# A change to a kernel

A Trainium2 kernel in Tile for eight cores. Each change is traced through the code before it is run; then its result is given, and at the end why.

## The inputs

From the reference program:

~~~python
D_MODEL = 1024
BATCH = 1
SEQ = 1024
DEPTH = 2
N_A = DEPTH // 2
N_B = DEPTH - N_A
LRU_WIDTH = D_MODEL
LRU_HEADS = 8
LRU_BLOCK = LRU_WIDTH // LRU_HEADS
LRU_CONV = 4
LRU_C = 8.0
N_HEADS = 8
HEAD_DIM = D_MODEL // N_HEADS
Q_BLOCK = 128
D_FF = 3 * D_MODEL
FFN_CONV = 3
DN_ALPHA = (2 * DEPTH) ** 0.25
DN_BETA = (8 * DEPTH) ** -0.25
LN_EPS = 1e-5
kernel_name = "yoco_rglru_stickbreak_convffn_deepnorm"
_drawn_inputs = setup_float32
def setup_float32(seed: int = 0) -> dict:
    key = jax.random.key(0)
    ks = jax.random.split(key, 24)
    f32 = jnp.float32
    def nrm(k, shape, fan_in, gain=1.0):
        return jax.random.normal(k, shape, f32) * (gain * fan_in ** -0.5)
    def small(k, shape):
        return 0.01 * jax.random.normal(k, shape, f32)
    W, HD = LRU_WIDTH, N_HEADS * HEAD_DIM
    u = jax.random.uniform(ks[8], (N_A, W), f32, minval=0.9, maxval=0.999)
    s = u ** (1.0 / LRU_C)
    lru_a_param = jnp.log(s) - jnp.log1p(-s)
    kv_w = jnp.concatenate([nrm(ks[11], (D_MODEL, HD), D_MODEL),
                            nrm(ks[12], (D_MODEL, HD), D_MODEL, DN_BETA)], axis=1)
    return {
        "x": jax.random.normal(ks[0], (BATCH, SEQ, D_MODEL), f32),
        "lru_w_in": nrm(ks[1], (N_A, D_MODEL, 2 * W), D_MODEL),
        "lru_b_in": small(ks[2], (N_A, 2 * W)),
        "lru_conv_w": nrm(ks[3], (N_A, LRU_CONV, W), LRU_CONV),
        "lru_conv_b": small(ks[4], (N_A, W)),
        "lru_w_gates": nrm(ks[5], (N_A, LRU_HEADS, LRU_BLOCK, 2 * LRU_BLOCK), LRU_BLOCK),
        "lru_b_gates": small(ks[6], (N_A, LRU_HEADS, 2 * LRU_BLOCK)),
        "lru_a_param": lru_a_param,
        "lru_w_out": nrm(ks[9], (N_A, W, D_MODEL), W, DN_BETA),
        "lru_b_out": small(ks[10], (N_A, D_MODEL)),
        "kv_w": kv_w,
        "attn_w_q": nrm(ks[13], (N_B, D_MODEL, HD), D_MODEL),
        "attn_w_out": nrm(ks[14], (N_B, HD, D_MODEL), HD, DN_BETA),
        "ffn_w_up": nrm(ks[15], (DEPTH, D_MODEL, 2 * D_FF), D_MODEL),
        "ffn_conv_w": nrm(ks[16], (DEPTH, FFN_CONV, 2 * D_FF), FFN_CONV),
        "ffn_conv_b": small(ks[17], (DEPTH, 2 * D_FF)),
        "ffn_w_down": nrm(ks[18], (DEPTH, D_FF, D_MODEL), D_FF, DN_BETA),
        "ln_g": 1.0 + small(ks[19], (DEPTH, 2, D_MODEL)),
        "ln_b": small(ks[20], (DEPTH, 2, D_MODEL)),
    }
def setup_float32(seed=0):
    import zlib
    import numpy as np
    out = dict(_drawn_inputs(seed))
    spreads = {}
    factors = {'lru_b_in': 4.072,
     'lru_conv_b': 4.596,
     'lru_b_gates': 62.106,
     'lru_b_out': 7.919,
     'ffn_conv_b': 8.0,
     'ln_g': 2.688,
     'ln_b': 2.768}
    for name, (base, spread) in spreads.items():
        noise = np.random.default_rng([zlib.crc32(name.encode()), seed]).standard_normal(out[name].shape)
        drawn = base * np.exp(spread * noise) if base else spread * noise
        out[name] = __import__('jax').numpy.asarray(drawn.astype(out[name].dtype))
    for name, factor in factors.items():
        out[name] = (out[name] * factor).astype(out[name].dtype)
    return out
def setup_inputs():
    return {k: jnp.asarray(v).astype(jnp.bfloat16) for k, v in setup_float32(0).items()}
~~~

## The kernel

This version passes the check below.

~~~python
from concourse import mybir
import concourse.bass as bass
from concourse.masks import make_identity
A = mybir.ActivationFunctionType
O = mybir.AluOpType
BF = mybir.dt.bfloat16
F32 = mybir.dt.float32
I32 = mybir.dt.int32
E = mybir.EngineType
GROUPS = [list(range(8))]
ALPHA = 4 ** 0.25
EPS = 1e-5
NH = 2
HT = 512
WT = 3
ON = 64
SCALE = 128 ** -0.5
def input_shard_spec():
    c = ("core_a", "core_b", "hbm")
    return {
        "lru_conv_w": (None, None, c),
        "lru_conv_b": (None, c),
        "lru_w_gates": (None, c, None, None),
        "lru_b_gates": (None, c, None),
        "lru_a_param": (None, c),
        "attn_w_q": (None, None, c),
    }
def kernel(tc, ins, outs):
    nc = tc.nc
    out = outs[0][0]
    x = ins["x"][0]
    V, S, T, P, SY = nc.vector, nc.scalar, nc.tensor, nc.gpsimd, nc.sync
    import contextlib
    with contextlib.ExitStack() as es:
        cp = es.enter_context(tc.sbuf_pool(name="const", bufs=1))
        wp = es.enter_context(tc.sbuf_pool(name="wts", bufs=1))
        ap = es.enter_context(tc.sbuf_pool(name="act", bufs=1))
        tp = es.enter_context(tc.sbuf_pool(name="tmp", bufs=2))
        ps = es.enter_context(tc.psum_pool(name="ps", bufs=1))
        pid = SY.partition_id()
        def psum(tag, bufs, shape, dt=F32):
            return ps.tile(shape, dt, name=tag, tag=tag, bufs=bufs)
        def mmt():
            return psum("mm", 4, [128, 512])
        def tps():
            return psum("tp", 2, [128, 8, 128], BF)
        es.enter_context(tc.manual_schedule(engines={E.PE, E.Activation, E.DVE, E.Pool}))
        def keep_warm(n):
            if n:
                pw = mmt()
                for _ in range(n):
                    T.matmul(pw[:], lhsT=ident[:], rhs=ident[:].unsqueeze(1).to_broadcast([128, 4, 128]), start=True, stop=True)
        ident = cp.tile([128, 128], BF, name="ident")
        make_identity(nc, ident[:])
        w_up, w_dn = [None, None], [None, None]
        def new_dn(l):
            w_dn[l] = [wp.tile([128, 8, 1024], BF, name=f"w_dn{l}{j}", tag=f"w_dn{j}") for j in range(3)]
        new_dn(0)
        xr = []
        def load_x(b):
            t = w_dn[0][1][:, b]
            SY.dma_start(out=t, in_=x[b * 128:(b + 1) * 128, :])
            xr.append(t)
        stgA = cp.tile([10, 128], BF, name="stgA")
        stgB = cp.tile([72, 128], BF, name="stgB")
        stg2 = cp.tile([8, 2, 384], BF, name="stg2")
        S.dma_start(out=stgA[2:6, :], in_=ins["lru_conv_w"][0])
        S.dma_start(out=stgA[6:7, :], in_=ins["lru_conv_b"][:, :])
        S.dma_start(out=stgA[7:9, :], in_=ins["lru_b_gates"][0, 0].rearrange("(h n) -> h n", h=2))
        S.dma_start(out=stgA[9:10, :], in_=ins["lru_a_param"][:, :])
        for b in range(4):
            load_x(b)
        SY.dma_start(out=stgA[0:2, :], in_=ins["lru_b_in"][0].rearrange("(h n) -> h n", h=2)[:, bass.ds(pid * 128, 128)])
        w_in = wp.tile([128, 8, 2, 128], BF, name="w_in", tag="w_in")
        win_v = ins["lru_w_in"][0].rearrange("(a p) (h n) -> p a h n", p=128, h=2)
        for a, b, h in ((0, 4, 1), (4, 8, 1), (0, 8, 0)):
            SY.dma_start(out=w_in[:, a:b, h, :], in_=win_v[:, a:b, h, bass.ds(pid * 128, 128)])
        wg = wp.tile([128, 256], BF, name="wg")
        P.dma_start(out=wg[:], in_=ins["lru_w_gates"][0, 0])
        P.dma_start(out=stgB[0:8, :], in_=ins["lru_b_out"][0].rearrange("(a n) -> a n", a=8))
        P.dma_start(out=stgB[8:40, :], in_=ins["ln_g"].rearrange("l i (a n) -> (l i a) n", a=8))
        P.dma_start(out=stgB[40:72, :], in_=ins["ln_b"].rearrange("l i (a n) -> (l i a) n", a=8))
        for b in range(4, 8):
            load_x(b)
        xo_r = ap.tile([128, 1024], BF, name="xo_r", tag="xr", bufs=4)
        for h in range(NH):
            SY.dma_start(out=xo_r[h * 64:(h + 1) * 64, :], in_=x[bass.ds(pid * 64 + h * 512, 64), :])
        SY.dma_start(out=stg2[0:6], in_=ins["ffn_conv_w"].rearrange("l k (h n) -> (l k) h n", h=2)[:, :, bass.ds(pid * 384, 384)])
        SY.dma_start(out=stg2[6:8], in_=ins["ffn_conv_b"].rearrange("l (h n) -> l h n", h=2)[:, :, bass.ds(pid * 384, 384)])
        flight = []
        DEP = mybir.DependencyInfo(mybir.DependencyClass.Sync, mybir.DependencyReason.DATA)
        def wload(dst, src, depth=3, after=None):
            d = SY.dma_start(out=dst, in_=src)
            if after is not None:
                tc.add_manual_dep(d.ins, after.ins.name, DEP, reason="load pacing")
            if len(flight) >= depth:
                tc.add_manual_dep(d.ins, flight[-depth].ins.name, DEP, reason="load pacing")
            flight.append(d)
        def load_k(dst, src, step, depth=3, aa=None, after=None):
            for a in aa or range(0, dst.shape[1], step):
                wload(dst[:, a:a + step], src[:, a:a + step], depth, after)
        w_out = wp.tile([128, 8, 1024], BF, name="w_out", tag="w_1k")
        load_k(w_out, ins["lru_w_out"][0].rearrange("(a p) n -> p a n", p=128), 1)
        def load_up(l, n=8, after=None):
            t = wp.tile([128, 8, 2, 384], BF, name=f"w_up{l}", tag="w_up")
            v = ins["ffn_w_up"][l].rearrange("(a p) (h n) -> p a h n", p=128, h=2)
            w_up[l] = t
            def piece(i, after=None):
                a, h = i // 2 * 2, i % 2
                wload(t[:, a:a + 2, h, :], v[:, a:a + 2, h, bass.ds(pid * 384, 384)], after=after)
            for i in range(n):
                piece(i)
            return piece
        def load_dn(l, j, **kw):
            load_k(w_dn[l][j], ins["ffn_w_down"][l].rearrange("(r j p) n -> j p r n", j=3, p=128)[j], 1, 3 + l, **kw)
        up_piece = load_up(0, 1)
        xT = [w_dn[0][2][:, h * 4:h * 4 + 4, :].rearrange("p a (b n) -> p (a b) n", b=2) for h in range(NH)]
        ones = cp.tile([128, 128], BF, name="ones")
        P.memset(ones[:], 1.0 / 1024)
        maskneg = cp.tile([128, 128], BF, name="maskneg")
        P.memset(maskneg[:], 0.0)
        P.affine_select(out=maskneg[:], in_=maskneg[:], pattern=[[-1, 128]], compare_op=O.is_gt,
                        fill=-1e30, base=0, channel_multiplier=1)
        zeros = cp.tile([128, 1], F32, name="zeros")
        tab = cp.tile([128, 1], F32, name="tab")
        P.memset(zeros[:], 0.0)
        xb = tp.tile([128, 3 + 1024], BF, name="xb", tag="pb")
        P.memset(xb[:, 0:3], 0.0)
        comm = {}
        def open_comm(bufs, n):
            cm = tc.collective(replica_groups=GROUPS, shared_outs=[b[:] for b in bufs], sems=n)
            comm["cm"], comm["cc"], comm["i"] = cm, cm.__enter__(), 0
        def close_comm():
            comm["cm"].__exit__(None, None, None)
        def exchange(dst, src, **kw):
            cc = comm["cc"]
            sem = cc.sems[comm["i"]]
            comm["i"] += 1
            n = cc.remote_dma_broadcast_einops(dst, src, remote_sem=sem, **kw)
            cc.wait_inc(sem, n, acquire=[dst])
        def table(func):
            S.activation(out=tab[:], in_=zeros[:], func=func)
        def transpose_x(b, eng):
            pt = [tps(), psum("mm", 4, [128, 8, 128], BF)] if eng is S else [tps()] * 2
            for a in range(8):
                T.transpose(pt[a // 4][:, a], xr[b][:, a * 128:(a + 1) * 128], ident[:])
            dst = xT[b // 4][:, :, (b % 4) * 128:(b % 4) * 128 + 128]
            V.tensor_copy(out=dst[:, 0:4], in_=pt[0][:, 0:4])
            (S.copy if eng is S else eng.tensor_copy)(out=dst[:, 4:8], in_=pt[1][:, 4:8])
        parA = cp.tile([128, 10], F32, name="parA")
        parB = cp.tile([128, 72], F32, name="parB")
        par2 = cp.tile([128, 6, 8], F32, name="par2")
        B_Y, B_X, CW, CB, BGI, BGR, APM = 0, 1, 2, 6, 7, 8, 9
        LG, LB = 8, 40
        def col(i, n=1):
            return parA[:, i:i + n]
        der = cp.tile([128, 8], F32, name="der")
        dg = tp.tile([128, 4, 128], BF, name="dg", tag="ge")
        def params_a():
            pt = tps()
            T.transpose(pt[:, 0, 0:10], stgA[:], ident[0:10, 0:10])
            V.tensor_copy(out=parA[:], in_=pt[:, 0, 0:10])
        def params_der():
            S.activation(out=der[:, 2:3], in_=col(APM), func=A.Softplus, scale=-1.0)
            V.tensor_scalar(out=der[:, 3:5], in0=parA[:, BGI:BGI + 2], scalar1=0.5, scalar2=None, op0=O.mult)
            for k in range(4):
                V.tensor_scalar(out=dg[:, k], in0=ident[:], scalar1=col(CW + k), scalar2=None, op0=O.mult)
            V.tensor_scalar(out=der[:, 1:2], in0=der[:, 2:3], scalar1=-4.0, scalar2=None, op0=O.mult)
        def params_b():
            pt = tps()
            T.transpose(pt[:, 0, 0:72], stgB[:], ident[0:72, 0:72])
            V.tensor_copy(out=parB[:], in_=pt[:, 0, 0:72])
            V.tensor_scalar(out=parB[:, LG:LG + 32], in0=parB[:, LG:LG + 32], scalar1=0.375, scalar2=None, op0=O.mult)
            pt = tps()
            for i in range(6):
                T.transpose(pt[:, 0, i * 8:i * 8 + 8], stg2[:, i // 3, (i % 3) * 128:(i % 3) * 128 + 128], ident[0:8, 0:8])
            V.tensor_copy(out=par2[:].rearrange("p a b -> p (a b)"), in_=pt[:, 0, 0:48])
        hs = tp.tile([128, 1024], F32, name="hs", tag="m_a", bufs=3)
        lru_src = [ap.tile([128, 8, ON], BF, name=f"lru_src{h}", tag=f"f_src{h}0") for h in range(NH)]
        L = [{}, {}]
        def lru_p(h, hh, ks=range(8)):
            if ks[0] == 0:
                L[h]["yx"[hh]] = mmt()
            p = L[h]["yx"[hh]]
            for k in ks:
                T.matmul(p[:], lhsT=w_in[:, k, hh], rhs=xT[h][:, k], start=(k == 0), stop=(k == 7))
        def lru_xb(h):
            S.activation(out=xb[:, 3 + h * HT:3 + (h + 1) * HT], in_=L[h]["x"][:], func=A.Identity, bias=col(B_X))
        def lru_conv(h):
            p = mmt()
            for k in range(4):
                T.matmul(p[:], lhsT=dg[:, k], rhs=xb[:, h * HT + k:h * HT + k + HT], start=(k == 0), stop=(k == 3))
            xc = tp.tile([128, HT], BF, name="xc", tag="ob", bufs=4)
            S.activation(out=xc[:], in_=p[:], func=A.Identity, bias=col(CB))
            L[h]["xc"] = xc
        def lru_gates(h):
            gr, gi = mmt(), mmt()
            T.matmul(gr[:], lhsT=wg[:, 128:256], rhs=L[h]["xc"][:], start=True, stop=True)
            T.matmul(gi[:], lhsT=wg[:, 0:128], rhs=L[h]["xc"][:], start=True, stop=True)
            L[h]["gr"], L[h]["gi"] = gr, gi
        def lru_tanh(h, g, b):
            t = tp.tile([128, HT], F32, name=f"t{g}", tag="acc", bufs=5)
            S.activation(out=t[:], in_=L[h]["g" + g][:], func=A.Tanh, bias=der[:, b:b + 1], scale=0.5)
            L[h]["t" + g] = t
        def lru_a(h):
            av = tp.tile([128, HT], F32, name="av", tag="acc", bufs=5)
            S.activation(out=av[:], in_=L[h]["tr"][:], func=A.Exp, bias=der[:, 1:2], scale=der[:, 1:2])
            L[h]["av"] = av
        def lru_a2(h):
            tr, av = (L[h][n] for n in ("tr", "av"))
            V.scalar_tensor_tensor(out=tr[:], in0=av[:], scalar=-1.0, in1=av[:], op0=O.mult, op1=O.mult)
            V.tensor_scalar(out=tr[:], in0=tr[:], scalar1=1.0, scalar2=0.0, op0=O.add, op1=O.max)
            L[h]["a2"] = tr
        def lru_gx(h):
            gx = tp.tile([128, HT], F32, name="gx", tag="wt", bufs=WT)
            V.scalar_tensor_tensor(out=gx[:], in0=L[h]["ti"][:], scalar=1.0, in1=L[h]["xc"][:], op0=O.add, op1=O.mult)
            L[h]["gx"] = gx
        def lru_sqrt(h):
            a2 = L[h]["a2"]
            S.activation(out=a2[:], in_=a2[:], func=A.Sqrt, scale=0.25)
            if h == 0:
                V.memset(a2[:, 0:1], 0.5)
        def lru_gelu(h):
            yg = tp.tile([128, HT], BF, name="yg", tag="ob", bufs=4)
            S.activation(out=yg[:], in_=L[h]["y"][:], func=A.Gelu_apprx_tanh, bias=col(B_Y))
            L[h]["yg"] = yg
        def lru_scan(h):
            a2, gx, yg = L[h]["a2"], L[h]["gx"], L[h]["yg"]
            V.tensor_tensor(out=gx[:], in0=gx[:], in1=a2[:], op=O.mult)
            hv = hs[:, h * HT:(h + 1) * HT]
            V.tensor_tensor_scan(out=hv, data0=L[h]["av"][:], data1=gx[:],
                                 initial=(0.0 if h == 0 else hs[:, HT - 1:HT]), op0=O.mult, op1=O.add)
            L[h]["last"] = V.tensor_tensor(out=lru_src[h][:].rearrange("p a b -> p (a b)"), in0=hv, in1=yg[:], op=O.mult)
            exchange(lru_dst[h][:], lru_src[h][:], rearrange="R p S f -> S p R f")
        MAGIC = 0x5F3759DF
        bias_t = {}
        def bias_tile(idx):
            if idx not in bias_t:
                bias_t[idx] = tp.tile([128, 8, ON], BF, name=f"lnb{idx}", tag="lnb")
                P.tensor_copy(out=bias_t[idx][:], in_=parB[:, LB + idx * 8:LB + idx * 8 + 8].unsqueeze(2).to_broadcast([128, 8, ON]))
            return bias_t[idx]
        class Norm:
            def __init__(self, pm, res, idx, nm):
                self.pm, self.res, self.idx, self.nm = pm, res, idx, nm
            def sums(self):
                self.yb = tp.tile([128, 8, ON], BF, name="yb")
                self.sq = tp.tile([128, 8, ON], BF, name="sq")
                yb, sq = self.yb, self.sq
                for g in range(2):
                    r = slice(g * 4, g * 4 + 4)
                    V.scalar_tensor_tensor(out=yb[:, r], in0=self.res[:, r], scalar=ALPHA, in1=self.pm[:, r], op0=O.mult, op1=O.add)
                    if g == 0:
                        S.activation(out=sq[:, 0:4], in_=yb[:, 0:4], func=A.Square)
                V.tensor_tensor(out=sq[:, 4:8], in0=yb[:, 4:8], in1=yb[:, 4:8], op=O.mult)
            def stats(self, tag="tp"):
                self.s1 = mmt() if tag == "mm" else psum("tp", 2, [128, 512])
                self.s2 = psum("tp", 2, [128, 512])
                for s, t in ((self.s1, self.yb), (self.s2, self.sq)):
                    for a in range(8):
                        T.matmul(s[:, 0:ON], lhsT=ones[:], rhs=t[:, a], start=(a == 0), stop=(a == 7))
                self.m2 = tp.tile([128, ON], F32, name="m2")
                S.activation(out=self.m2[:], in_=self.s1[:, 0:ON], func=A.Square)
            def root(self, mid=None):
                s1, s2, yb, idx = self.s1[:, 0:ON], self.s2[:, 0:ON], self.yb, self.idx
                m2 = self.m2
                xc = tp.tile([128, 8, ON], F32, name="xcen")
                def centre(a):
                    r = slice(2 * a, 2 * a + 2)
                    V.tensor_tensor(out=xc[:, r], in0=yb[:, r], in1=s1.unsqueeze(1).to_broadcast([128, 2, ON]), op=O.subtract)
                    for i in (2 * a, 2 * a + 1):
                        g = parB[:, LG + idx * 8 + i:LG + idx * 8 + i + 1]
                        if i % 2 == 0 or i == 3:
                            S.activation(out=xc[:, i], in_=xc[:, i], func=A.Copy, scale=g)
                        else:
                            P.tensor_scalar(out=xc[:, i], in0=xc[:, i], scalar1=g, scalar2=None, op0=O.mult)
                vv = tp.tile([128, ON], F32, name="vv")
                r0 = tp.tile([128, ON], I32, name="r0")
                rs = r0[:].bitcast(F32)
                t = tp.tile([128, ON], F32, name="t")
                centre(0)
                V.scalar_tensor_tensor(out=vv[:], in0=s2, scalar=EPS, in1=m2[:], op0=O.add, op1=O.subtract)
                centre(1)
                V.tensor_scalar(out=vv[:], in0=vv[:], scalar1=EPS, scalar2=None, op0=O.max)
                centre(2)
                V.tensor_scalar(out=r0[:], in0=vv[:].bitcast(I32), scalar1=-0.5, scalar2=float(MAGIC), op0=O.mult, op1=O.add)
                if mid:
                    mid()
                centre(3)
                V.tensor_tensor(out=t[:], in0=rs, in1=rs, op=O.mult)
                V.tensor_tensor(out=t[:], in0=t[:], in1=vv[:], op=O.mult)
                V.scalar_tensor_tensor(out=t[:], in0=t[:], scalar=-10.0 / 3, in1=t[:], op0=O.add, op1=O.mult)
                V.scalar_tensor_tensor(out=t[:], in0=t[:], scalar=5.0, in1=rs, op0=O.add, op1=O.mult)
                self.xc, self.t = xc, t
            def mul(self, sl):
                n = sl(self.xc).shape
                t = self.t[:].unsqueeze(1)
                if len(n) == 4:
                    t = t.unsqueeze(1)
                V.tensor_tensor(out=sl(self.sq), in0=sl(self.xc), in1=t.to_broadcast(list(n)), op=O.mult)
        gdst = {}
        def new_gdst(nm, ab):
            for h in range(NH):
                gdst[nm, h] = ap.tile([128, 8, 8, ON], BF, name=f"{nm}{h}", tag=f"xg{ab}{h}")
            return [gdst[nm, h] for h in range(NH)]
        def gather2(ln, h, pieces=1):
            xn = ap.tile([128, 8, ON], BF, name=f"xn{ln.nm}", tag="xn", bufs=4)
            dst = gdst[ln.nm[:2], h]
            bt = bias_tile(ln.idx)
            n = 8 // pieces
            for c in range(pieces):
                r = slice(c * n, c * n + n)
                ln.mul(lambda t: t[:, r])
                ln.last = V.tensor_tensor(out=xn[:, r], in0=ln.sq[:, r], in1=bt[:, r], op=O.add)
                exchange(dst[:, r], xn[:, r], repeat="R p a f -> S p a R f")
            return xn
        class Two:
            def __init__(self):
                self.t = [mmt().rearrange("p (a f) -> p a f", a=8) for _ in range(2)]
            def __getitem__(self, k):
                a = k[1]
                if isinstance(a, int):
                    return self.t[a // 4][:, a % 4]
                return self.t[a.start // 4][:, 0:4]
        def proj_out(w, src, nk, bias=None):
            pm = psum("acc", 2, [128, 8, ON])
            for a in range(8):
                for k in range(nk):
                    T.matmul(pm[:, a], lhsT=w[:, k, a * 128:(a + 1) * 128], rhs=src(k), start=(k == 0),
                             stop=(k == nk - 1 and bias is None))
                if bias is not None:
                    T.matmul(pm[:, a], lhsT=bias, rhs=ident[0:72, a:a + 1].to_broadcast([72, ON]), start=False, stop=True)
            return pm
        ffn_h = {}
        def cw(l, k, hh, j):
            return par2[:, hh * 3 + j, l * 3 + k:l * 3 + k + 1]
        def cb(l, hh, j):
            return par2[:, hh * 3 + j, 6 + l:7 + l]
        def f_bufs(l):
            return [[ap.tile([128, 8, ON], BF, name=f"f_dst{l}{h}{j}", tag=f"f_dst{h}{j}") for j in range(3)] for h in range(NH)]
        class Up:
            def __init__(self, l, h, j, xg, fdst):
                self.a = (l, h, j, xg, fdst)
                self.pu, self.ob = [None, None], [None, None]
            def mm(self, hh, ks=range(8)):
                l, h, j, xg, fdst = self.a
                if ks[0] == 0:
                    self.pu[hh] = mmt()
                pu = self.pu[hh]
                for k in ks:
                    T.matmul(pu[:], lhsT=w_up[l][:, k, hh, j * 128:(j + 1) * 128], rhs=xg[:, k], start=(k == 0), stop=(k == 7))
            def conv(self, hh):
                l, h, j, xg, fdst = self.a
                pu = self.pu[hh]
                w = [cw(l, k, hh, j) for k in range(3)]
                acc = tp.tile([128, HT + 2], F32, name="acc_f", tag="acc", bufs=5)
                n = HT if h else HT + 2
                if h == 0:
                    V.memset(acc[:, HT:], 0.0)
                S.activation(out=acc[:, 0:HT], in_=pu[:], func=A.Identity, bias=cb(l, hh, j), scale=w[2])
                V.scalar_tensor_tensor(out=acc[:, 2:n], in0=pu[:, 0:n - 2], scalar=w[0], in1=acc[:, 2:n], op0=O.mult, op1=O.add)
                m = min(n, HT + 1)
                V.scalar_tensor_tensor(out=acc[:, 1:m], in0=pu[:, 0:m - 1], scalar=w[1], in1=acc[:, 1:m], op0=O.mult, op1=O.add)
                if h == 0:
                    ffn_h[l, hh, j] = ap.tile([128, 2], F32, name=f"hist{l}{hh}{j}")
                    P.tensor_copy(out=ffn_h[l, hh, j][:], in_=acc[:, HT:])
                else:
                    V.tensor_tensor(out=acc[:, 0:2], in0=acc[:, 0:2], in1=ffn_h[l, hh, j][:], op=O.add)
                self.ob[hh] = acc
            def post(self):
                l, h, j, xg, fdst = self.a
                src = ap.tile([128, 8, ON], BF, name=f"f_src{l}{h}{j}", tag=f"f_src{h}{j}")
                ge = tp.tile([128, HT], BF, name="ge")
                S.activation(out=ge[:], in_=self.ob[0][:, 0:HT], func=A.Gelu_apprx_tanh)
                eng = V if (h, j) == (1, 2) else P
                eng.tensor_tensor(out=src[:].rearrange("p a b -> p (a b)"), in0=ge[:], in1=self.ob[1][:, 0:HT], op=O.mult)
                exchange(fdst[h][j][:], src[:], rearrange="R p S f -> S p R f")
            def rest(self):
                self.conv(0)
                self.conv(1)
                self.post()
            def all(self):
                self.mm(0)
                self.mm(1)
                self.rest()
        def down(l, dst, js, pm=None, aa=range(8), two=False):
            first = pm is None
            if first:
                pm = Two() if two else psum("acc", 2, [128, 8, ON])
            for a in aa:
                for j in js:
                    for R in range(8):
                        T.matmul(pm[:, a], lhsT=w_dn[l][j][:, R, a * 128:(a + 1) * 128], rhs=dst[j][:, R],
                                 start=(first and a in ((0, 4) if two else (0,)) and j == 0 and R == 0), stop=(j == 2 and R == 7), skip_group_check=True)
            return pm
        QTT = ap.tile([128, 2, HT], BF, name="QTT", tag="xr", bufs=4)
        QT = [QTT[:, h] for h in range(NH)]
        KT = ap.tile([128, 1024], BF, name="KT", tag="xr", bufs=4)
        VV = ap.tile([128, 8, 128], BF, name="VV", tag="xr", bufs=4)
        open_p = {}
        def att_p(key, w, dst, xg, ks=range(8)):
            if ks[0] == 0:
                open_p[key] = mmt()
            p = open_p[key]
            for k in ks:
                T.matmul(p[:], lhsT=w(k), rhs=xg[:, k], start=(k == 0), stop=(k == 7))
            if ks[-1] == 7:
                S.copy(out=dst, in_=p[:])
        def att_k(h, xg, ks=range(8)):
            att_p(("k", h), lambda k: w_kv[:, k, 0], KT[:, h * HT:(h + 1) * HT], xg, ks)
        def att_q(h, xg, ks=range(8)):
            att_p(("q", h), lambda k: w_q[:, k], QT[h], xg, ks)
        def att_v(h, xg, ts=range(4)):
            if ts[0] == 0:
                open_p["v", h] = mmt()
            pv = open_p["v", h]
            for t in ts:
                for k in range(8):
                    T.matmul(pv[:, t * 128:(t + 1) * 128], lhsT=xg[:, k, 2 * t:2 * t + 2, :], rhs=w_kv[:, k, 1],
                             start=(k == 0), stop=(k == 7))
            if ts[-1] == 3:
                S.copy(out=VV[:, h * 4:h * 4 + 4].rearrange("p a b -> p (a b)"), in_=pv[:])
        att = {}
        def att_z(i):
            h, qi = i // 4, i % 4
            kv = (i + 1) * 128
            qT = QT[h][:, qi * 128:(qi + 1) * 128]
            m = tp.tile([128, 1024], F32, name="m_a", tag="m_a", bufs=3)
            for c0 in reversed(range(0, kv, 512)):
                c1 = min(c0 + 512, kv)
                pz = mmt()
                if c1 == kv:
                    d0 = kv - 128
                    T.matmul(pz[:, d0 - c0:c1 - c0], lhsT=ident[:], rhs=maskneg[:], start=True, stop=False)
                    T.matmul(pz[:, d0 - c0:c1 - c0], lhsT=qT, rhs=KT[:, d0:c1], start=False, stop=True)
                    if d0 > c0:
                        T.matmul(pz[:, 0:d0 - c0], lhsT=qT, rhs=KT[:, c0:d0], start=True, stop=True)
                else:
                    T.matmul(pz[:], lhsT=qT, rhs=KT[:, c0:c1], start=True, stop=True)
                S.activation(out=m[:, c0:c1], in_=pz[:, 0:c1 - c0], func=A.Sigmoid, scale=-SCALE)
            att[i] = m
        def att_s(i, c0, c1, sub):
            kv = (i + 1) * 128
            if c1 == kv:
                pb = tp.tile([128, 1032], F32, name="pb", tag="pb")
                wt = tp.tile([128, 1024], BF, name="wt", tag="wt", bufs=WT)
                att[i] = (att[i], pb, wt)
                V.memset(pb[:, kv:kv + 1], 1.0)
            m, pb, wt = att[i]
            V.tensor_tensor_scan(out=pb[:, c0:c1][:, ::-1], data0=m[:, c0:c1][:, ::-1], data1=zeros[:, 0:1].to_broadcast([128, c1 - c0]),
                                 initial=(1.0 if c1 == kv else pb[:, c1:c1 + 1]), op0=O.mult, op1=O.add)
            if sub is not None:
                att_d(i, c0, c1, sub)
        def att_d(i, c0, c1, sub):
            m, pb, wt = att[i]
            sub.tensor_tensor(out=wt[:, c0:c1], in0=pb[:, c0 + 1:c1 + 1], in1=pb[:, c0:c1], op=O.subtract)
        def att_t(i, t0=0, t1=None):
            n = i + 1
            t1 = n if t1 is None else t1
            if t1 == n:
                att["T", i] = tp.tile([128, 8, 128], BF, name="wT")
            pt = tps()
            for t in range(t0, t1):
                T.transpose(pt[:, t], att[i][2][:, t * 128:(t + 1) * 128], ident[:])
            S.copy(out=att["T", i][:, t0:t1], in_=pt[:, t0:t1])
        def att_o(i, po):
            qi = i % 4
            pof = po[:].rearrange("p a b -> p (a b)")
            for t in reversed(range(i + 1)):
                T.matmul(pof[:, qi * 128:(qi + 1) * 128], lhsT=VV[:, t], rhs=att["T", i][:, t], start=(t == i), stop=(t == 0))
        def att_send(h, po):
            src = ap.tile([128, 8, ON], BF, name=f"at_src{h}", tag=f"f_src{h}1")
            att["send"] = S.copy(out=src[:], in_=po[:])
            exchange(at_dst[h][:], src[:], rearrange="R p S f -> S p R f")
        lru_dst = [ap.tile([128, 8, ON], BF, name=f"lru_dst{h}") for h in range(NH)]
        xa, xb_g = new_gdst("xa", "A"), new_gdst("xb", "B")
        fdst = f_bufs(0)
        at_dst = [ap.tile([128, 8, ON], BF, name="at_dst0"), lru_dst[0]]
        open_comm(lru_dst + xa + fdst[0] + fdst[1] + xb_g + at_dst[:1], 16)
        keep_warm(8)
        for b in range(4):
            transpose_x(b, S)
            if b < 3:
                keep_warm(1)
            if b == 1:
                params_a()
        params_der()
        lru_p(0, 1)
        lru_xb(0)
        table(A.Tanh)
        lru_p(0, 0, range(4))
        lru_conv(0)
        transpose_x(4, V)
        transpose_x(5, V)
        lru_gates(0)
        lru_p(0, 0, range(4, 8))
        lru_tanh(0, "r", 4)
        lru_a(0)
        lru_tanh(0, "i", 3)
        lru_a2(0)
        transpose_x(6, V)
        lru_gx(0)
        lru_sqrt(0)
        transpose_x(7, S)
        lru_gelu(0)
        keep_warm(4)
        lru_scan(0)
        for i in range(1, 8):
            up_piece(i, L[0]["last"])
        load_dn(0, 0, aa=range(4))
        lru_p(1, 1)
        lru_xb(1)
        params_b()
        pt = tps()
        for a in range(8):
            T.transpose(pt[:, a], xo_r[:, a * 128:(a + 1) * 128], ident[:])
        xoT = ap.tile([128, 8, 128], BF, name="xoT", tag="xr", bufs=4)
        V.tensor_copy(out=xoT[:], in_=pt[:])
        bias_tile(0)
        lru_conv(1)
        lru_p(1, 0, range(4))
        lru_gates(1)
        res = [xoT[:, :, h * 64:(h + 1) * 64] for h in range(NH)]
        pm = proj_out(w_out, lambda k: lru_dst[0][:, k, :], 8, bias=stgB[:])
        lru_tanh(1, "r", 4)
        lru_tanh(1, "i", 3)
        table(A.Exp)
        lru_p(1, 0, range(4, 8))
        lru_gx(1)
        n0 = Norm(pm, res[0], 0, "xa0")
        n0.sums()
        n0.stats()
        n0.root()
        res[0] = gather2(n0, 0, 2)
        load_dn(0, 0, aa=range(4, 8), after=n0.last)
        load_dn(0, 1)
        load_dn(0, 2)
        w_q = wp.tile([128, 8, 128], BF, name="w_q")
        load_k(w_q, ins["attn_w_q"][0].rearrange("(a p) n -> p a n", p=128), 4)
        w_kv = wp.tile([128, 8, 2, 128], BF, name="w_kv", tag="w_in")
        kv_v = ins["kv_w"].rearrange("(a p) (h n) -> p a h n", p=128, h=2)
        for h in range(2):
            for a in (0, 4):
                wload(w_kv[:, a:a + 4, h, :], kv_v[:, a:a + 4, h, bass.ds(pid * 128, 128)])
        w_o = wp.tile([128, 8, 1024], BF, name="w_o", tag="w_1k")
        load_k(w_o, ins["attn_w_out"][0].rearrange("(a p) n -> p a n", p=128), 1)
        load_up(1)
        lru_a(1)
        lru_a2(1)
        lru_sqrt(1)
        lru_gelu(1)
        lru_scan(1)
        keep_warm(20)
        bias_tile(1)
        def up(l, h, j):
            return Up(l, h, j, (xc_g if l else xa)[h], fdst)
        u00, u01 = up(0, 0, 0), up(0, 0, 1)
        u00.mm(0)
        u00.conv(0)
        u00.mm(1)
        pm = proj_out(w_out, lambda k: lru_dst[1][:, k, :], 8, bias=stgB[:])
        n1 = Norm(pm, res[1], 0, "xa1")
        n1.sums()
        u01.mm(0, range(4))
        n1.stats()
        n1.root()
        u01.mm(0, range(4, 8))
        res[1] = gather2(n1, 1, 2)
        u00.conv(1)
        u00.post()
        u01.mm(1)
        u01.rest()
        up(0, 0, 2).all()
        up(0, 1, 0).all()
        pm = down(0, fdst[0], (0, 1))
        down(0, fdst[0], (2,), pm)
        n0 = Norm(pm, res[0], 1, "xb0")
        n0.sums()
        u11, u12 = up(0, 1, 1), up(0, 1, 2)
        u11.mm(0, range(4))
        n0.stats()
        n0.root()
        u11.mm(0, range(4, 8))
        u11.mm(1)
        res[0] = gather2(n0, 0)
        bias_tile(2)
        u11.rest()
        u12.all()
        table(A.Sigmoid)
        pm = down(0, fdst[1], (0,), two=True)
        att_k(0, xb_g[0])
        down(0, fdst[1], (1,), pm)
        down(0, fdst[1], (2,), pm)
        n1 = Norm(pm, res[1], 1, "xb1")
        n1.sums()
        att_q(0, xb_g[0], range(4))
        n1.stats()
        n1.root(lambda: att_q(0, xb_g[0], range(4, 8)))
        att_v(0, xb_g[0], range(2))
        res[1] = gather2(n1, 1, 2)
        for i in range(4):
            att_z(i)
        att_v(0, xb_g[0], range(2, 4))
        for i in range(4):
            att_s(i, 0, i * 128 + 128, P if i < 3 else V)
        po = psum("acc", 2, [128, 8, ON])
        keep_warm(3)
        att_t(0)
        keep_warm(1)
        att_t(1)
        att_o(0, po)
        keep_warm(1)
        att_o(1, po)
        keep_warm(3)
        att_t(2)
        att_k(1, xb_g[1], range(2))
        att_t(3)
        att_o(2, po)
        att_k(1, xb_g[1], range(2, 5))
        att_o(3, po)
        att_send(0, po)
        att_k(1, xb_g[1], range(5, 8))
        att_q(1, xb_g[1])
        close_comm()
        new_dn(1)
        load_dn(1, 0, aa=range(4), after=n1.last)
        load_dn(1, 0, aa=range(4, 8), after=att["send"])
        load_dn(1, 1, aa=range(5), after=att["send"])
        xc_g = new_gdst("xc", "A")
        open_comm(at_dst[1:] + xc_g[:1], 3)
        pm = proj_out(w_o, lambda k: at_dst[0][:, k, :], 8)
        n0 = Norm(pm, res[0], 2, "xc0")
        n0.sums()
        n0.stats("mm")
        n0.root()
        res[0] = gather2(n0, 0, 2)
        load_dn(1, 1, aa=range(5, 8), after=n0.last)
        load_dn(1, 2, after=n0.last)
        att_z(4)
        att_z(5)
        att_z(6)
        att_s(4, 512, 640, P)
        att_s(4, 0, 512, P)
        att_v(1, xb_g[1])
        att_z(7)
        po = psum("acc", 2, [128, 8, ON])
        fdst = f_bufs(1)
        u00, u01, u02 = (up(1, 0, j) for j in range(3))
        u00.mm(0, range(4))
        att_t(4)
        table(A.Gelu_apprx_tanh)
        att_s(5, 512, 768, P)
        att_s(5, 0, 512, P)
        att_s(6, 512, 896, P)
        att_s(6, 0, 512, P)
        att_s(7, 512, 1024, P)
        att_s(7, 0, 512, V)
        att_o(4, po)
        u00.mm(0, range(4, 8))
        att_t(5)
        u00.mm(1, range(4))
        att_o(5, po)
        u00.conv(0)
        att_t(6)
        u00.mm(1, range(4, 8))
        att_t(7, 4, 8)
        att_o(6, po)
        att_t(7, 0, 4)
        u01.mm(0, range(4))
        att_o(7, po)
        att_send(1, po)
        close_comm()
        fin = [ap.tile([128, 8, 512], BF, name=f"fin{h}", tag=f"xgB{h}") for h in range(NH)]
        open_comm(xc_g[1:] + fdst[0] + fdst[1] + fin, 12)
        u00.conv(1)
        u00.post()
        u01.mm(0, range(4, 8))
        u01.conv(0)
        u01.mm(1, range(4))
        pm = proj_out(w_o, lambda k: at_dst[1][:, k, :], 8)
        n1 = Norm(pm, res[1], 2, "xc1")
        n1.sums()
        u01.mm(1, range(4, 8))
        n1.stats()
        n1.root()
        res[1] = gather2(n1, 1, 2)
        u01.conv(1)
        u01.post()
        u02.all()
        pm0 = down(1, fdst[0], (0,))
        up(1, 1, 0).all()
        up(1, 1, 1).all()
        down(1, fdst[0], (1,), pm0)
        u12 = up(1, 1, 2)
        u12.all()
        down(1, fdst[0], (2,), pm0)
        bias_tile(3)
        def norm2(h, pm):
            return Norm(pm, res[h], 3, f"xd{h}")
        def rows(h, n):
            xn = ap.tile([128, 8, ON], BF, name=f"xn{n.nm}", tag="xn", bufs=4)
            frt = ap.tile([128, 512], BF, name=f"fr{h}", tag="xr", bufs=4)
            xw = xn[:].rearrange("p (v u) f -> p v u f", u=2)
            xv = xn[:].rearrange("p (v u) f -> p v (u f)", u=2)
            sq, bt = (t[:].rearrange("p (u v) f -> p v u f", u=2) for t in (n.sq, bias_tile(3)))
            for c in range(2):
                n.mul(lambda t: t[:].rearrange("p (u v) f -> p v u f", u=2)[:, 2 * c:2 * c + 2])
                V.tensor_tensor(out=xw[:, 2 * c:2 * c + 2], in0=sq[:, 2 * c:2 * c + 2], in1=bt[:, 2 * c:2 * c + 2], op=O.add)
            yield
            for c in range(2):
                pt = tps()
                for v in range(2):
                    T.transpose(pt[:, v], xv[:, 2 * c + v], ident[:])
                fc = frt[:, c * 256:c * 256 + 256]
                if c == 0:
                    S.copy(out=fc, in_=pt[:, 0:2].rearrange("p a b -> p (a b)"))
                else:
                    V.tensor_copy(out=fc, in_=pt[:, 0:2].rearrange("p a b -> p (a b)"))
                send_out(h, frt, c)
            yield
        def send_out(h, frt, c):
            cs = slice(c * 256, c * 256 + 256)
            exchange(fin[h][:, :, cs], frt[:, cs], repeat="R p c -> S p R c")
            for u in range(2):
                o = u * 512 + c * 256
                SY.dma_start(out=out[h * HT:(h + 1) * HT, o:o + 256].rearrange("(s f) c -> f s c", s=8),
                             in_=fin[h][u * 64:(u + 1) * 64, :, cs])
        n0 = norm2(0, pm0)
        n0.sums()
        pm = down(1, fdst[1], (0,), two=True)
        n0.stats()
        n0.root()
        down(1, fdst[1], (1,), pm)
        down(1, fdst[1], (2,), pm, aa=range(2))
        r0 = rows(0, n0)
        next(r0)
        next(r0)
        down(1, fdst[1], (2,), pm, aa=range(2, 8))
        n1 = norm2(1, pm)
        n1.sums()
        n1.stats()
        n1.root()
        r1 = rows(1, n1)
        next(r1)
        next(r1)
        close_comm()
~~~

## The check

Each version is built for the chip and then run in the instruction-level simulator with its race detector on. The run must end, and the outputs must be finite and agree with the reference within bounds. A version can fail by a data race, a semaphore race, a deadlock, NaN or inf, wrong values, a read of memory that it has not written, or a refusal by the build. The simulator fills memory that was never written with NaN and refuses most reads of bytes that still belong to an earlier tile. Tile gives a tile its slot at its first write; tiles of one tag take their slots in the order in which the code first writes them, while other ready work may be reordered; a deadlock over slots is found when the kernel is built.

## Change 1, to the kernel above

~~~diff
--- before.py
+++ after.py
@@ -588,38 +588,31 @@
         table(A.Sigmoid)
         pm = down(0, fdst[1], (0,), two=True)
         att_k(0, xb_g[0])
-        down(0, fdst[1], (1,), pm)
+        att_q(0, xb_g[0])
+        down(0, fdst[1], (1,), pm, aa=range(3))
+        att_z(0)
+        att_z(1)
+        down(0, fdst[1], (1,), pm, aa=range(3, 6))
+        att_z(2)
+        down(0, fdst[1], (1,), pm, aa=range(6, 8))
+        att_z(3)
+        for i in range(4):
+            att_s(i, 0, i * 128 + 128, P if i < 3 else V)
         down(0, fdst[1], (2,), pm)
         n1 = Norm(pm, res[1], 1, "xb1")
         n1.sums()
-        att_q(0, xb_g[0], range(4))
+        att_v(0, xb_g[0], range(2))
         n1.stats()
-        n1.root(lambda: att_q(0, xb_g[0], range(4, 8)))
-        att_v(0, xb_g[0], range(2))
+        n1.root(lambda: att_v(0, xb_g[0], range(2, 4)))
+        po = psum("acc", 2, [128, 8, ON])
+        att_t(0)
+        att_t(1)
+        att_t(2)
+        att_t(3)
+        for i in range(4):
+            att_o(i, po)
+        att_send(0, po)
         res[1] = gather2(n1, 1, 2)
-        for i in range(4):
-            att_z(i)
-        att_v(0, xb_g[0], range(2, 4))
-        for i in range(4):
-            att_s(i, 0, i * 128 + 128, P if i < 3 else V)
-        po = psum("acc", 2, [128, 8, ON])
-        keep_warm(3)
-        att_t(0)
-        keep_warm(1)
-        att_t(1)
-        att_o(0, po)
-        keep_warm(1)
-        att_o(1, po)
-        keep_warm(3)
-        att_t(2)
-        att_k(1, xb_g[1], range(2))
-        att_t(3)
-        att_o(2, po)
-        att_k(1, xb_g[1], range(2, 5))
-        att_o(3, po)
-        att_send(0, po)
-        att_k(1, xb_g[1], range(5, 8))
-        att_q(1, xb_g[1])
         close_comm()
         new_dn(1)
         load_dn(1, 0, aa=range(4), after=n1.last)
@@ -630,17 +623,20 @@
         pm = proj_out(w_o, lambda k: at_dst[0][:, k, :], 8)
         n0 = Norm(pm, res[0], 2, "xc0")
         n0.sums()
+        att_k(1, xb_g[1], range(4))
         n0.stats("mm")
-        n0.root()
+        n0.root(lambda: att_k(1, xb_g[1], range(4, 8)))
+        att_q(1, xb_g[1])
         res[0] = gather2(n0, 0, 2)
         load_dn(1, 1, aa=range(5, 8), after=n0.last)
         load_dn(1, 2, after=n0.last)
+        att_v(1, xb_g[1], range(2))
         att_z(4)
         att_z(5)
+        att_v(1, xb_g[1], range(2, 4))
         att_z(6)
         att_s(4, 512, 640, P)
         att_s(4, 0, 512, P)
-        att_v(1, xb_g[1])
         att_z(7)
         po = psum("acc", 2, [128, 8, ON])
         fdst = f_bufs(1)
~~~

### Trace

1. The diff, hunk by hunk.
- Hunk 1: `att_q(0)` whole, `att_z(0..3)` and `att_s(0..3)` move inside the `two=True` group of `down(0, fdst[1], ...)`; `att_v(0)` moves around `n1.stats()`; `att_t(0..3)` now run in a row before all `att_o`; `att_send(0)` comes before `gather2(n1, 1, 2)`; `keep_warm`, `att_k(1)`, `att_q(1)` leave. Tags: "mm" (4), "tp" (2), "acc" in PSUM (2), "m_a" (3), "pb", "wt" (3), "wT", `xn`, exchange semaphores.
- Hunk 2: `att_k(1)` and `att_q(1)` move around `n0.stats("mm")`. Tag "mm", `KT`, `QT[1]`.
- Hunk 2, end: `att_v(1)` splits around `att_z(4)`, `att_z(5)`. Tag "mm", `VV`.

2. The ordering in force. `tc.manual_schedule(engines={E.PE, E.Activation, E.DVE, E.Pool})` is entered; its body is not printed. By its name, each of the four engines runs in code order. The Trainium skill, page "PSUM — Partial Sum Buffer", states that the ScalarE, VectorE and GpSimdE queues are strict FIFO and that matmuls start and complete in program order. A tile that needs a slot whose release stands later on the same engine can therefore never be written.

3. Tag "mm" in hunk 1. `Two()` takes two of the four slots, first written by `down(0, fdst[1], (0,), two=True)` at a=0 and a=4, and holds them until `n1.sums()`. Does the moved work ever need three more at once? `att_k(0)` takes slot three, freed by `S.copy(out=dst, in_=p[:])`. `att_q(0)` takes slot four, freed likewise. `att_z(i)` for i=0..3 has kv = 128, 256, 384, 512, so `range(0, kv, 512)` yields only c0=0: one `pz` each, freed by the Sigmoid that follows it on ScalarE. Two slots rotate, and `pv` of `att_v(0)` comes after the sums.

4. PSUM written-bits of the interleaved groups. The `pz` tiles are separate live tiles from the two `Two` tiles, each [128, 512] fp32, one 2 KiB bank. Their `start=True` matmuls clear their own bank only, so the partial sums of `pm` survive. In `att_o`, i=0..3 write columns 0:128 to 384:512 of `po`, each group ending at `stop=(t == 0)` before the next `start`; only bits are cleared, the data stays.

5. Tag "m_a", `bufs=3`. `att_z(0..2)` take the three slots (`hs` is dead after `lru_scan(1)`). The Sigmoid of `att_z(3)` on ScalarE waits for m0, whose only reader is the scan in `att_s(0)` on VectorE. That scan needs the Sigmoid of z0, already issued, and a "pb" slot. Nothing on VectorE stands between that depends on z3. This wait resolves.

6. Tags "pb" (pool default 2) and "wt" (`WT = 3`) in `att_s`. pb0, pb1 take the slots; `V.memset(pb[:, kv:kv + 1], 1.0)` for i=2 waits for the Pool subtract of i=0, for i=3 for that of i=1; both can run. wt0, wt1, wt2 are written on Pool. wt3 is written by `sub.tensor_tensor(out=wt[:, c0:c1], ...)` with `sub = V`, and needs a fourth slot. wt0 is released only when `T.transpose(pt[:, t], att[i][2][:, ...])` of `att_t(0)` has run on TensorE.

7. What now stands before `att_t(0)` on TensorE? In the old order `n1.sums()`, `n1.stats()` and `gather2` came before `att_s`, so nothing between `att_s(3)` and `att_t(0)` needed VectorE. In the new order TensorE runs `down(0, fdst[1], (2,), pm)`, `att_v(0, range(2))`, then the `n1.stats()` matmuls `T.matmul(s[:, 0:ON], lhsT=ones[:], rhs=t[:, a], ...)` reading `yb` and `sq`, then `att_v(0, range(2, 4))`, then `att_t(0)`. `yb` is written by `V.scalar_tensor_tensor(out=yb[:, r], ...)` in `n1.sums()`, which on VectorE follows the write of wt3. The chain: wt3 write (VectorE) needs a slot → `att_t(0)` transposes (TensorE) → behind the stats matmuls → need `yb` → behind the wt3 write. wt1 and wt2 are freed later still, by `att_t(1)` and `att_t(2)`. With code order kept per engine, this is a cycle.

8. Tag "wT". `tp.tile([128, 8, 128], BF, name="wT")` gives no `bufs`, and `tp` has `bufs=2`. The old order kept at most two live: t0, t1, o0, o1, t2, t3, o2, o3. The new order is t0, t1, t2, t3, then o0..o3. The copy `S.copy(out=att["T", i][:, t0:t1], in_=pt[:, t0:t1])` for i=2 waits for wT0, read only by `att_o(0)` on TensorE, which follows the transposes of `att_t(3)`. Can those run? Their `pt` needs a "tp" slot: pt0 and pt1 take the slots after `s1`, `s2` are read in `root`; pt2 takes that of pt0 after copy 0; pt3 takes that of pt1 after copy 1, which has wT1. So the t3 transposes run, `att_o(0)` follows with wT0 and `VV` (its copy precedes `att_t(0)` on ScalarE), wT0 is freed, copy 2 proceeds, and `att_o(1)` frees wT1 for copy 3. No cycle arises here.

9. Exchanges. The first comm still holds 16: `att_send(0)` now takes index 13 and the two pieces of `gather2` 14 and 15. `att_k(1)` and `att_q(1)` read `xb_g[1]` after `close_comm()`, once `wait_inc(..., acquire=[dst])` has covered it, as `att_v(1)` already did.

10. Tag "mm" in hunk 2. `att_k(1, range(4))` opens one tile, `s1` a second; the key tile is freed in `mid`, `s1` after `centre(3)`, `att_q(1)` takes a third. Then `pv` stays open over `att_z(4)` (c0=512, 0) and `att_z(5)`, leaving three rotating slots, each freed by a Sigmoid before the `VV` copy. `QT[1]` and `KT[:, 512:]` are written before `att_z(4)`, `VV[:, 4:8]` before `att_o(4)`.

11. Weighing. Steps 3 to 5 and 8 to 10 close. Step 7 gives a slot cycle on tag "wt" across VectorE and TensorE that holds on every schedule keeping code order on those engines; only a reordering under `manual_schedule` would break it. A deadlock over slots is found at build, ahead of any run-time fault. The forecast is a deadlock.

Verdict before the run: it deadlocks (chance of passing: 6 in 100).

### Result

The version deadlocked.

~~~text
concourse.bass_interp.DeadlockException: Deadlock detected!
Tile wt_1445 (needed by I-1448, InstTensorTensor from kernel.py::455) is waiting for a slot of tag 'wt' (without tag= or offset=, a tile's tag is its name) of pool 'tmp' (bufs=3); all of that tag's slots are held by wt_1430, wt_1435, wt_1440.
If the tiles on a line above must be live at the same time, raise bufs= for their tag or give some of them another tag.
Core 0, ins I-1515, InstTensorScalarPtr from kernel.py::251 deadlocked waiting for instruction I-1448, InstTensorTensor from kernel.py::455 to start in instruction I-1515
Core 0, ins I-1516, InstActivation from kernel.py::253 deadlocked waiting for instruction I-1515, InstTensorScalarPtr from kernel.py::251 to complete in instruction I-1516
Core 0, ins I-1517, InstTensorScalarPtr from kernel.py::251 deadlocked waiting for instruction I-1515, InstTensorScalarPtr from kernel.py::251 to start in instruction I-1517
Core 0, ins I-1518, InstTensorTensor from kernel.py::254 deadlocked waiting for instruction I-1517, InstTensorScalarPtr from kernel.py::251 to complete in instruction I-1518
Core 0, ins I-1538, InstMatmult from kernel.py::260 deadlocked waiting for instruction I-1515, InstTensorScalarPtr from kernel.py::251 to complete in instruction I-1538
Core 0, ins I-1539, InstMatmult from kernel.py::260 deadlocked waiting for instruction I-1515, InstTensorScalarPtr from kernel.py::251 to complete in instruction I-1539
Core 0, ins I-1539, InstMatmult from kernel.py::260 deadlocked waiting for instruction I-1538, InstMatmult from kernel.py::260 to start in instruction I-1539
Core 0, ins I-1540, InstMatmult from kernel.py::260 deadlocked waiting for instruction I-1539, InstMatmult from kernel.py::260 to start in instruction I-1540
Core 0, ins I-1541, InstMatmult from kernels/tile_own_2b755
~~~

## Trying a fix

Step 7 found it: wt_1445 is wt3, its write I-1448 stands on VectorE, wt_1430, wt_1435 and wt_1440 hold tag 'wt', and I-1515 is behind it. The write must leave VectorE; Pool does so without a fourth buffer, whereas later VectorE placement before `root` would block PSUM release.

~~~diff
--- before.py
+++ after.py
@@ -598,5 +598,5 @@
         att_z(3)
         for i in range(4):
-            att_s(i, 0, i * 128 + 128, P if i < 3 else V)
+            att_s(i, 0, i * 128 + 128, P)
         down(0, fdst[1], (2,), pm)
         n1 = Norm(pm, res[1], 1, "xb1")
~~~

VectorE now passes to the sums and `root`. Pool waits for `att_t(0)`, which needs the stats matmuls and the VectorE reads of `s1` and `s2`, but no Pool product of `root`. The gain multiplies on Pool only delay `gather2`. No space is added. The remaining risk is the tags "wT" and "tp" and the reordered exchanges, which this stop hid; recounting them gives no cycle. Chance of passing: 85 in 100.

The patched version passed the check.

The run confirms the cure and that two `wT` slots carry four transposes, though the patched version was not run on a chip. "The write must leave VectorE" is too strong: it could stay there with `att_t(0)` moved ahead of the `n1.stats()` matmuls on TensorE. The patch gives up the fourth subtract on VectorE, so the Pool products of `root` queue behind it. Each hunk alone is unproven.

## Why change 1 failed

A slot is freed only after its tile's last access (for the `wt` tiles here, the last reader), and under `tc.manual_schedule` an instruction of a listed engine waits for its predecessor on the same engine to start. The slot rule comes from the message and the code, the order from the message's "to start". The printed message breaks off at matmuls that wait for I-1515; that `att_t(0)`, which frees the first `wt` slot, stands behind the stats matmuls on TensorE is read from the code. In the original kernel the loop over `att_s` came after `n1.sums()`, `n1.stats()` and `gather2`, so `att_t(0)` needed nothing behind the fourth write.

On a chip. The build stops while the instructions are being ordered, so no program exists and nothing reaches a chip.

The trace in hindsight. Step 7 decided it, building on the count in step 6 of four `wt` tiles against three slots. Step 2 rested on a guess from the name of `manual_schedule`, whose body is not printed; the message settles it, since instructions wait for their predecessor on the same engine "to start". The trace named no second fault. Step 8, that two `wT` slots suffice for t0, t1, t2, t3 before o0, is borne out: the patched version keeps that order and the two slots, and passes. Steps 9 and 10, on the exchanges and on tag "mm" in hunk 2, agree with that pass too.

To carry over. When code under a manual per-engine schedule is reordered, count the live tiles of each tag against `bufs`; for the write that needs a freed slot, check that the releasing reader neither is a later instruction of the writer's engine nor waits for one, whether by its own operands or slots or through the work queued before it on its engine.
